# A change to a kernel

A Trainium2 kernel in Tile. Each change is traced through the code before it is run; then its result is given, and at the end why.

## The inputs

From the reference program:

~~~python
D_MODEL = 1024
BATCH = 1
SEQ = 256
DEPTH = 1
N_MEM = 256
D_FF = 2816
NORM_EPS = 1e-6
NEG_INF = -1e30
FORCE_SCORE = 1e4
NSA_HEADS = 8
NSA_GROUPS = 2
NSA_HPG = NSA_HEADS // NSA_GROUPS
NSA_HEAD_DIM = 64
CMP_BLOCK = 32
CMP_STRIDE = 16
CMP_HIDDEN = 256
SEL_BLOCK = 64
SEL_TOPK = 16
WINDOW = 512
WIN_QBLOCK = 128
SEL_QCHUNK = 16
REL_BUCKETS = 32
REL_MAX_DIST = 128
DN_HEADS = 4
DN_HEAD_DIM = 128
DN_CONV = 4
DN_CHUNK = 64
X_HEADS = 4
X_HEAD_DIM = 128
N_BRANCH = 3
NSA_Q = NSA_HEADS * NSA_HEAD_DIM
NSA_KV = NSA_GROUPS * NSA_HEAD_DIM
DN_W = DN_HEADS * DN_HEAD_DIM
X_W = X_HEADS * X_HEAD_DIM
IN_SPLITS = (NSA_Q, 6 * NSA_KV, 3 * NSA_HEADS, 3 * DN_W, DN_HEADS, DN_HEADS, DN_W, X_W)
IN_WIDTH = NSA_Q + 6 * NSA_KV + 3 * NSA_HEADS + 3 * DN_W + 2 * DN_HEADS + DN_W + X_W
DEPTH_2 = 2
D_CONV = D_MODEL // 2
D_POOL = D_MODEL // 2
CONV_K = 31
POOL_WINDOWS = (2, 4, 8, 16)
N_POOL_GROUPS = len(POOL_WINDOWS)
POOL_GROUP = D_POOL // N_POOL_GROUPS
N_BRANCHES = 2
def setup_inputs(seed=0):
    out = dict(first_inputs(seed))
    for name, value in second_inputs(seed + 1).items():
        if name != "x":
            out[name + "_2"] = value
    return out
def setup_inputs(seed=0):
    import zlib
    import numpy as np
    out = dict(_drawn_inputs(seed))
    spreads = {}
    factors = {'ffn1_pre_norm': 2.872,
     'ffn1_post_norm': 4.124,
     'cmp_pos_k': 8.0,
     'dn_out_norm': 3.703,
     'mem_norm': 8.0,
     'mix_post_norm': 4.019,
     'ffn2_pre_norm': 4.852,
     'ffn2_post_norm': 6.469,
     'mixer_norm_g_2': 5.493,
     'b_ada_2': 3.068,
     'conv_b_2': 8.0,
     'conv_ln_g_2': 8.0,
     'conv_ln_b_2': 8.0,
     'b_conv_out_2': 8.0,
     'pool_scale_2': 3.626,
     'ffn_norm_g_2': 3.329,
     'b_router_group_2': 8.0,
     'b_router_expert_2': 8.0}
    for name, (base, spread) in spreads.items():
        noise = np.random.default_rng([zlib.crc32(name.encode()), seed]).standard_normal(out[name].shape)
        drawn = base * np.exp(spread * noise) if base else spread * noise
        out[name] = jnp.asarray(drawn.astype(out[name].dtype))
    for name, factor in factors.items():
        out[name] = (out[name] * factor).astype(out[name].dtype)
    return out
~~~

## The kernel

This version passes the check below. Parts that the changes do not touch are left out, as marked.

~~~python
import ml_dtypes
import numpy as np
from collections import deque
from contextlib import ExitStack
import concourse.bass as bass
import concourse.bacc as bacc
import concourse.tile as tile
from concourse import mybir
from concourse.bass_utils import run_bass_kernel_spmd
F32 = mybir.dt.float32
F32R = mybir.dt.float32r
BF16 = mybir.dt.bfloat16
# ... lines 13 to 15 left out
PSUM = bass.MemoryType.PSUM
T = 256
KD = 8
EPS = 1e-6
def fm(v):
    return np.ascontiguousarray(np.asarray(v).reshape(-1, 128).T)
def blocks(w, order):
# ... lines 23 to 26 left out
    ns = [o[1] for o in order]
    b = w4[ks, ns]
# ... lines 29 to 33 left out
class Packer:
# ... lines 35 to 38 left out
    def add(self, name, arr):
        arr = np.asarray(arr)
        arr = arr.reshape(arr.shape[0], -1)
        if arr.shape[0] < 128:
            arr = np.concatenate([arr, np.zeros((128 - arr.shape[0], arr.shape[1]), np.float32)], 0)
        self.off[name] = (self.width, arr.shape[1])
        self.parts.append(arr)
        self.width += arr.shape[1]
    def array(self):
        return np.ascontiguousarray(np.concatenate(self.parts, 1).astype(np.float32, copy=False))
def pack_ffn(w_gate, w_up, w_down):
    wg = np.asarray(w_gate)
    both = np.concatenate([wg, np.asarray(w_up)], 1)
# ... lines 52 to 56 left out
def bucket(dist):
    exact = 16
    d = np.maximum(dist, 1).astype(np.float32)
    lb = exact + (np.log(d / np.float32(exact)) / np.float32(np.log(128 / exact)) * np.float32(16)).astype(np.int32)
    return np.where(dist < exact, dist, np.minimum(lb, 31))
def const_arrays(base, mix, mixt, mixb):
    base.add("ident", np.eye(128))
    base.add("ones", np.ones((128, 128)))
    base.add("eps", np.full((128, 1), EPS))
    i = np.arange(128)
    same = (i[:, None] // 64) == (i[None, :] // 64)
    mix.add("Amask", ((i[:, None] <= i[None, :]) & same) * 1.0)
    mix.add("Bmask", ((i[:, None] > i[None, :]) & same) * 1.0)
    r, c = i[:, None] % 64, np.arange(64)[None, :]
    mixb.add("identc", (r == c) * 1.0)
    mixb.add("upperc", (r <= c) * 1.0)
# ... lines 73 to 76 left out
    dist = np.arange(384) - 127
    oh = np.zeros((128, 384), np.float32)
    bk = bucket(np.maximum(dist, 0))
    for m in range(384):
        if dist[m] < 0:
            oh[32, m] = 1.0
        else:
            oh[bk[m], m] = 1.0
    mixt.add("onehot", oh)
# ... lines 86 to 94 stand in the diff
MR = 8
YL = 1
LA = 5
MV = 3
TB = 4
NH2 = 10
SB = 2
STB = 1
EX = 11
# ... lines 104 to 121 left out
def pack(inp):
    I = {n: np.asarray(v) for n, v in inp.items()}
    g = {n: Packer() for n in ("base", "pre", "mix", "mixt", "mixb", "l2", "l2b")}
    base, mix = g["base"], g["mix"]
# ... lines 126 to 129 left out
    const_arrays(base, mix, g["mixt"], g["mixb"])
# ... lines 131 to 138 left out
    for base_c in (dn + 512, dn, dn + 1024):
        cols.append(np.arange(base_c, base_c + 512))
    for i in (0, 1, 2, 4):
        cols.append(np.arange(512 + i * 128, 512 + i * 128 + 128))
    for c in range(4):
        cols += [np.arange(c * 64, c * 64 + 64), np.arange((4 + c) * 64, (4 + c) * 64 + 64)]
    cols.append(np.arange(3360, 3872))
    cols.append(np.arange(2848, 3360))
# ... lines 147 to 149 left out
    tk = np.concatenate([np.arange(512 + 3 * 128, 512 + 4 * 128), np.arange(512 + 5 * 128, 512 + 6 * 128),
                         np.arange(1280, 1304), np.arange(2840, 2848)])
    wt = w[:, tk]
# ... lines 153 to 157 left out
    for n in ("nsa", "dn", "mem"):
        wb = I["w_branch_" + n][0]
        if n == "nsa":
            perm = np.concatenate([np.concatenate([np.arange(c * 64, c * 64 + 64), np.arange((4 + c) * 64, (4 + c) * 64 + 64)]) for c in range(4)])
# ... lines 162 to 164 left out
    for n in ("k", "v"):
        w1 = I[f"cmp_{n}_w1"][0]
        d["cw1" + n] = np.ascontiguousarray(w1.reshape(2, 8, 128, 256).transpose(0, 2, 1, 3).reshape(2, 128, 2048))
        w2 = I[f"cmp_{n}_w2"][0].reshape(2, 128, 64).transpose(1, 0, 2)
        if n == "k":
            w2 = np.concatenate([w2, w2], 2)
        mix.add("cw2" + n, w2)
        pos = I["cmp_pos_" + n][0].reshape(16, 2, 64)
        mix.add("pos" + n, pos.transpose(1, 2, 0).reshape(128, 16))
    g["pre"].add("rel", np.concatenate([I["rel_bias"], np.full((1, 8), -1e30, np.float32)], 0))
# ... lines 175 to 192 left out
    for l in range(2):
# ... lines 194 to 209 left out
        pw = q("pool_w").reshape(4, 128, 2, 128).transpose(1, 0, 2, 3)
# ... lines 211 to 218 left out
class Split:
# ... lines 220 to 222 left out
    def __getitem__(self, i):
        if self.parts[i] is None:
# ... lines 225 to 227 left out
            src = self.raw[:, i * hw:(i + 1) * hw]
# ... lines 229 to 239 left out
class Sums:
# ... lines 241 to 245 left out
    def square(self, x):
        sq = self.b.wk.tile([128, T], F32, name="sq", tag=self.b.sq[0], bufs=self.b.sq[1])
        self.b.nc.scalar.activation(sq, x, AF.Square)
        return sq
    def add(self, x):
        self.put(self.square(x))
    def put(self, sq):
        b = self.b
        self.last = b.nc.tensor.matmul(self.ss, lhsT=b.C("ones"), rhs=sq, start=self.i == 0, stop=self.i == self.n - 1)
# ... lines 255 to 271 left out
    def add(self, h):
        b, k = self.b, self.k
        nc = b.nc
        g = b.S(self.gain, k)
        p, q = (self.acc if k == 0 else (b.t1([128, T], "crp"), b.t1([128, T], "crq")))
        nc.scalar.activation(q, h, AF.Square, scale=g)
        nc.vector.scalar_tensor_tensor(p, h, g, self.x[:, k, :], ALU.mult, ALU.mult)
        if k:
            nc.gpsimd.tensor_tensor(self.acc[0], self.acc[0], p, ALU.add)
            nc.vector.tensor_tensor(self.acc[1], self.acc[1], q, ALU.add)
        self.k += 1
    def finish(self):
        self.ps = [self.b.psw([128, T], f"crs{i}") for i in range(2)]
        for i in range(2):
            self.last = self.b.nc.tensor.matmul(self.ps[i], lhsT=self.b.C("ones"), rhs=self.acc[i], start=True, stop=True)
# ... lines 287 to 299 left out
class Body:
    def __init__(self, tc, a, off, es, ring=4, hl=3):
# ... lines 302 to 304 left out
        self.cp = es.enter_context(tc.tile_pool(name="const", bufs=1))
# ... lines 306 to 311 left out
        self.dram = es.enter_context(tc.tile_pool(name="dram", bufs=1, space=bass.MemoryType.DRAM))
        self.tiles = {}
# ... lines 314 to 327 left out
    def phase(self, name, es, n1=6, nw=4, sq=("sq", 2)):
        self.sq = sq
        self.wk = es.enter_context(self.tc.tile_pool(name=name, bufs=2, reuse_waits="tile"))
        self.ps = es.enter_context(self.tc.tile_pool(name=name + "ps", bufs=1, space=PSUM, reuse_waits="tile"))
        self.n1 = n1
        self.nw = nw
    def C(self, name, i=None, n=1):
        t = self.tiles[name]
        return t if i is None else t[:, i:i + n]
# ... lines 337 to 369 left out
    def mm3t(self, out, w, k, n, x, tt, start, stop):
# ... lines 371 to 373 left out
        tk = slice(tt * 128, tt * 128 + 128)
# ... lines 375 to 380 left out
        return self.ps.tile(shape, dt, name=name, tag="w", bufs=self.nw)
# ... lines 382 to 389 left out
        nc.scalar.activation(s, ss_ps, AF.Sqrt, bias=self.C(eps), scale=1.0 / n)
# ... lines 391 to 428 left out
    def half(self, name):
# ... lines 430 to 450 left out
    def ffn_body(self, x, name, u, r, steps, side, mid=None, gap=None, sx=None):
# ... lines 452 to 477 left out
        for j in range(NH):
# ... lines 479 to 488 left out
            sg = self.t1([128, T], "sg")
# ... lines 490 to 524 left out
    def rel_bias(self):
        nc = self.nc
        pr = self.psw([8, 384], "prel")
        oh = self.load(self.a["c_mixt"], 384)
        nc.tensor.matmul(pr, lhsT=self.C("rel")[0:33, :], rhs=oh[0:33, 0:384], start=True, stop=True)
        relr = self.wk.tile([128, 512], F32, name="relr", tag="gr", bufs=2)[0:8, 0:384]
        nc.vector.tensor_copy(relr, pr)
        self.bias = self.dram.tile([8, 384], F32, name="reld")
# ... lines 533 to 540 left out
    def mem_norm(self):
# ... lines 542 to 546 left out
        for k in range(KD):
            u = self.t1([128, T], "u")
# ... lines 549 to 551 left out
    def mem_k(self):
# ... lines 553 to 555 left out
        for sl in range(2):
            w = self.wslot(a["memk"][sl])
            for i in range(2):
                ps = self.psw([128, T], name="mk")
                self.dense(w, i * KD, self.memn, ps)
                nc.scalar.copy(self.mK[:, sl * 2 + i, :], ps)
    def mem_v(self):
        nc, a = self.nc, self.a
        ps = [self.psw([128, 512], name="mv") for _ in range(2)]
# ... lines 565 to 571 left out
        for tt in range(2):
            nc.scalar.copy(self.mV[:, tt, :], ps[tt])
        yield
    def pc(self, shape, name, dt=F32):
        return self.ps.tile(shape, dt, name=name, tag="c", bufs=3)
    def e1(self, shape, name, dt=F32):
        return self.wk.tile(shape, dt, name=name, tag="e1", bufs=3)
    def c4(self, name):
        return self.pc([128, 4, 64], name)
    def h2(self, name):
        return self.wk.tile([128, 4, 64], F32, name=name, tag="h2", bufs=NH2)
    def pn(self, shape, name, dt=F32):
        return self.ps.tile(shape, dt, name=name, tag="n", bufs=2)
# ... lines 585 to 588 left out
    def t4(self, shape, name, dt=F32):
        return self.wk.tile(shape, dt, name=name, tag="t4", bufs=self.n4)
    def t2(self, shape, name, dt=F32):
        return self.wk.tile(shape, dt, name=name, tag="t2", bufs=self.n2)
    def t1(self, shape, name, dt=F32):
        return self.wk.tile(shape, dt, name=name, tag="t1", bufs=self.n1)
    def tr(self, out, in_, ident=None):
        n = in_.shape[0]
        return self.nc.tensor.transpose(out, in_, self.C("ident")[0:n, 0:n])
    def mixer(self, x, r, steps, dbg=None):
        with ExitStack() as es:
            self.phase("mixer", es, nw=3, sq=("g1", 2))
            self.load_consts("mix", self.wk)
            self.load_consts("mixb", self.wk)
            self.n4, self.n2, self.n1 = 8, 6, 3
            self.mixer_body(x, r, steps, dbg)
    def mixer_body(self, x, r, steps, dbg):
        nc, a, C = self.nc, self.a, self.C
# ... lines 607 to 609 left out
        def small(shape, name):
            return wk.tile(shape, F32, name=name, bufs=1)
        ws = [self.split(self.load(a["wtok"][s], 1152), 1152) for s in range(2)]
        V = small([128, 2, 256], "V")
        gab = small([128, 2, 32], "gab")
        ps = [self.psw([128, 288], name="tok") for _ in range(2)]
        for k in range(KD):
            for tt in range(2):
                self.mm3t(ps[tt], ws[k // 4][(k % 4) // 2], (k, k % 2), 288, u, tt, k == 0, k == KD - 1)
        for tt in range(2):
            nc.vector.tensor_copy(gab[:, tt, :], ps[tt][:, 256:288])
            nc.scalar.copy(V[:, tt, :], ps[tt][:, 0:256])
        th = small([128, 2, 28], "th")
        nc.scalar.activation(th[:, :, 0:24], gab[:, :, 0:24], AF.Tanh, scale=0.5)
# ... lines 624 to 630 stand in the diff
        nc.vector.scalar_tensor_tensor(na, z, -1.0, z, ALU.mult, ALU.min)
        ex = small([128, 2, 4], "ex")
        exd = nc.scalar.activation(ex, na, AF.Exp)
        ea = small([128, 4], "ea")
        with self.tc.issue_after(exd.ins):
            nc.scalar.activation(ea, C("alog"), AF.Exp)
        den = small([128, 2, 4], "den")
        nc.vector.tensor_scalar(den, ex, 2.0, None, ALU.add)
        nc.vector.reciprocal(den, den)
        sv = small([128, 2, 4], "sv")
        nc.vector.tensor_tensor(sv, ex, den, ALU.mult)
        s2 = small([128, 2, 4], "s2")
        nc.vector.tensor_tensor(s2, sv, sv, ALU.mult)
        hp = small([128, 2, 4], "hp")
        nc.vector.tensor_scalar(hp, s2, 1.0 / 17, 1.0 / 15, ALU.mult, ALU.add)
        for d in (13, 11, 9, 7, 5, 3, 1):
# ... lines 647 to 653 stand in the diff
        Tb = [self.m4([128, 4, 256], "Tb") for _ in range(2)]
        dap = self.bias[:, :]
        win = a["win"]
        wslots = {}
        def wchunk(ci, name):
            sl = ci // 2
            if sl not in wslots:
                wslots[sl] = self.wslot(win[sl])
            ps = self.psw([128, T], name=name)
# ... lines 663 to 670 stand in the diff
            nc.scalar.activation(y, ps, AF.Copy, scale=C("dnw", ci * 4 + 3))
            for i in (1, 2, 3):
                nc.vector.scalar_tensor_tensor(y[:, i:], ps[:, 0:T - i], C("dnw", ci * 4 + 3 - i), y[:, i:], ALU.mult, ALU.add)
            t = self.t1([128, T], "yt")
            turned = nc.scalar.activation(t, y, AF.Tanh, scale=0.5)
            if ci == TB:
# ... lines 677 to 777 stand in the diff
            X[tt] = self.h2("X")
            nc.vector.transpose(X[tt].rearrange("p h i -> p (h i)"), XT[tt].rearrange("p h i -> p (h i)"))
            XB[tt] = self.t2([128, 4, 128], "XB")
# ... lines 781 to 789 stand in the diff
                Y = self.h2("Y")
                nc.vector.tensor_tensor(Y, prod("py", MT[tt], X[tt]), bc(f"lvl{s}"), ALU.mult)
                if s < 32:
                    nc.vector.tensor_tensor(X[tt], X[tt], prod("px", XT[tt], Y), ALU.subtract)
# ... lines 794 to 843 stand in the diff
        for vi, n in enumerate("kv"):
            F = self.m2([128, 16, 32], "F")
            nc.gpsimd.memset(F[:, :, 30:32], 0.0)
            own = wchunk(12 + vi, "cmp")
            raw = self.e1([128, T], "raw2")
            nc.scalar.copy(raw, own)
            other = self.pn([128, T], "turn")
            nc.tensor.matmul(other[0:64], lhsT=C("ident")[64:128, 64:128], rhs=raw[64:128], start=True, stop=True)
            nc.tensor.matmul(other[64:128], lhsT=C("ident")[0:64, 0:64], rhs=raw[0:64], start=True, stop=True)
            for ps, flip in ((own, 0), (other, 1)):
                for par in range(2):
                    g = par ^ flip
                    pr_ = slice(par * 64, par * 64 + 64)
                    for hf in range(2):
                        src = ps[pr_, hf * 16:hf * 16 + 240].rearrange("p (c j r) -> p j c r", c=15, j=8, r=2)[:, :, :, par]
                        pos = C("pos" + n)[pr_, hf * 8:hf * 8 + 8].unsqueeze(2).to_broadcast([64, 8, 15])
                        nc.vector.tensor_tensor(F[pr_, hf * 8:hf * 8 + 8, g * 15:g * 15 + 15], src, pos, ALU.add)
# ... lines 861 to 868 left out
            nc.scalar.copy(part, pp)
# ... lines 870 to 873 left out
            nc.scalar.activation(tt_, ph, AF.Tanh, scale=0.5)
# ... lines 875 to 877 left out
            for kk in range(2):
                self.tr(pT[:, kk, :], hid[:, kk * 128:kk * 128 + 128])
            hT = self.e1([128, 2, 30], "hT")
            nc.vector.tensor_scalar(hT, pT, 0.5, None, ALU.mult)
            if n == "k":
                pk = self.pn([128, 30], "pkc")
                for kk in range(2):
                    nc.tensor.matmul(pk, lhsT=C("cw2k")[:, kk * 128:kk * 128 + 128], rhs=hT[:, kk, :], start=kk == 0, stop=kk == 1)
                nc.vector.tensor_copy(kcz[0:64, 0, :], pk[0:64, 0:15])
                nc.vector.tensor_copy(kcz[64:128, 1, :], pk[64:128, 15:30])
            else:
                pv = self.pn([15, 2, 64], "pvc")
                for g in range(2):
                    for kk in range(2):
                        nc.tensor.matmul(pv[:, g, :], lhsT=hT[:, kk, g * 15:g * 15 + 15], rhs=C("cw2v")[:, kk * 64:kk * 64 + 64],
                                         start=kk == 0, stop=kk == 1)
                nc.vector.tensor_copy(vc, pv)
        kz = self.m4([128, 2, 2, T], "kz")
        nc.gpsimd.memset(kz, 0.0)
        for br_ in range(2):
            ps = wchunk(14 + br_, "ksw")
            nc.scalar.copy(kz[0:64, br_, 0, :], ps[0:64, :])
            nc.scalar.copy(kz[64:128, br_, 1, :], ps[64:128, :])
# ... lines 901 to 906 left out
        for tt in range(2):
# ... lines 908 to 910 left out
        for tt in range(2):
# ... lines 912 to 915 left out
            mx = small([128, 4, 2], f"cmx{tt}")
            nc.vector.tensor_reduce(mx, lg, AX.X, ALU.max)
            nc.vector.tensor_tensor(lg, lg, mx.unsqueeze(3).to_broadcast([128, 4, 2, nb]), ALU.subtract)
            nc.scalar.activation(lg, lg, AF.Exp)
            sm = small([128, 4, 2], f"csm{tt}")
            nc.vector.tensor_reduce(sm, lg, AX.X, ALU.add)
            nc.vector.reciprocal(sm, sm)
            nc.vector.tensor_tensor(sm, sm, sg[:, tt, 0:8].rearrange("p (a c) -> p c a", a=2), ALU.mult)
# ... lines 924 to 927 left out
        for c in range(4):
            po = self.pn([128, T], "po")
            for tt in range(2):
# ... lines 931 to 933 left out
                if tt == 0:
# ... lines 935 to 938 left out
                    for g in range(2):
                        nc.vector.tensor_tensor(Pv[0][:, :, g, :], pl[0][:, :, g, :],
                                                Tb[g][:, c:c + 1, 127::-1].to_broadcast([128, 2, 128]), ALU.add)
                else:
                    pl, Pg = [], []
                    for b_ in range(2):
# ... lines 945 to 948 left out
                        Pg.append([P2[b_][:, g, :] for g in range(2)])
# ... lines 950 to 956 left out
                for b_, g in grp:
                    nc.scalar.activation(Pg[b_][g], Pg[b_][g], AF.Exp, bias=mx[:, b_, g:g + 1], accum_out=sm[:, b_, g:g + 1])
                nc.vector.reciprocal(sm, sm)
                nc.vector.tensor_tensor(sm, sm, sg[:, tt, 8:24].rearrange("p (b a c) -> p b a c", b=2, a=2)[:, :, :, c], ALU.mult)
# ... lines 961 to 965 left out
                for kt in range(nkt):
                    pT = self.pn([128, 2, 2, 128], "pT")
                    for b_, g in grp:
                        self.tr(pT[:, b_, g, :], Pg[b_][g][:, kt * 128:kt * 128 + 128])
                    t = self.m2([128, 2, 2, 128], "PT")
                    (nc.scalar.copy if kt else nc.vector.tensor_copy)(t, pT)
                    PT.append(t)
                pcT = self.pn([15, 2, 128], "pcT")
                for g in range(2):
                    self.tr(pcT[0:nb, g, :], Pc[:, tt, c, g, 0:nb])
                PcT = self.e1([15, 2, 128], "PcT")
                nc.scalar.copy(PcT[0:nb], pcT[0:nb])
# ... lines 978 to 986 left out
        if dbg:
            dbg("oN", nh.bitcast(F32))
            dbg("oD", dnh.bitcast(F32))
        mh, ml = self.m4([128, 4, T], "mh", F32R), self.m4([128, 4, T], "ml", F32R)
        for h in range(4):
            ps = wchunk(20 + h, "mq")
            qm = self.wk.tile([128, T], F32, name="qm", tag="qm", bufs=3)
            nc.scalar.copy(qm, ps)
# ... lines 995 to 1002 left out
            for tt in range(2):
                nc.scalar.activation(P[:, tt, :], pl[:, tt, :], AF.Exp, bias=mx[:, tt:tt + 1], scale=DN_SCALE, accum_out=sm[:, tt:tt + 1])
# ... lines 1005 to 1008 left out
            for kt in range(2):
                for tt in range(2):
                    self.tr(pT[:, kt, tt * 128:tt * 128 + 128], P[:, tt, kt * 128:kt * 128 + 128])
            PT = self.m2([128, 2, 256], "PTm")
            nc.vector.tensor_copy(PT, pT)
            po = self.pn([128, T], "pom")
            for kt in range(2):
                nc.tensor.matmul(po, lhsT=self.mV[:, kt, h * 128:h * 128 + 128], rhs=PT[:, kt, :], start=kt == 0, stop=kt == 1)
            self.xsplit(po, mh[:, h, :], ml[:, h, :])
# ... lines 1018 to 1032 stand in the diff
            nc.scalar.activation(t, ps, AF.Tanh, scale=0.5)
            nc.vector.scalar_tensor_tensor(z4[:, h, :], t, 1.0, ps, ALU.add, ALU.mult)
# ... lines 1035 to 1048 stand in the diff
            G = [self.wk.tile([128, 4, T], F32, name="G", tag="G", bufs=4) for _ in range(2)]
            for c2 in range(4):
                w = self.wslot(a["wbg"][bi * 4 + c2])
                for i in range(2):
                    ps = self.psw([128, T], name="bg")
                    self.dense(w, i * KD, u, ps)
                    nc.scalar.activation(G[c2 // 2][:, (c2 % 2) * 2 + i, :], ps, AF.Tanh, scale=0.5)
            return G
        def branch(n, G, xs):
            for sl in range(2):
                wb = self.wslot(a["wb_" + n][sl])
                for i in range(4):
                    ps = self.psw([128, T], name="br")
# ... lines 1062 to 1073 left out
        for sl, i, t in branch("dn", G1, (dnh, dnl)):
            nc.vector.tensor_tensor(t, t, G0[sl][:, i, :], ALU.add)
            mg.append(t)
        mgh = [self.t4([128, 4, T], "mgh", F32R) for _ in range(2)]
        mgl = [self.t4([128, 4, T], "mgl", F32R) for _ in range(2)]
        for ci in range(KD):
            h_, l_ = mgh[ci // 4][:, ci % 4, :], mgl[ci // 4][:, ci % 4, :]
            nc.scalar.mul(h_, mg[ci], 0.5)
            nc.vector.scalar_tensor_tensor(l_, mg[ci], 0.5, h_.bitcast(F32), ALU.mult, ALU.subtract)
# ... lines 1083 to 1085 left out
        for sl in range(4):
            w = self.wslot(a["wout"][sl])
            ps = (self.pc if sl < 2 else self.pn)([128, 2, T], "ho")
            for i in range(2):
                for k in range(KD):
                    self.mm3(ps[:, i, :], w, i * KD + k, (mgh[k // 4], mgl[k // 4]), k % 4, k == 0, k == KD - 1)
                hs.append(ps[:, i, :])
# ... lines 1093 to 1099 left out
    def ada(self, l):
        nc, a, C = self.nc, self.a, self.C
# ... lines 1102 to 1104 left out
        for r in range(3):
            acc = self.wk.tile([128, 2048], F32, name="adaacc", tag="adaacc", bufs=1)
            for k in range(KD):
                w = self.load(a[f"ada{l}"][r * KD + k])
                for h in range(2):
                    c = slice(h * 1024, h * 1024 + 1024)
# ... lines 1111 to 1117 left out
            for b in range(4):
                nc.tensor.matmul(ps[b * 32:b * 32 + 32], lhsT=C("ones")[:, 0:32], rhs=acc[:, b * 512:b * 512 + 512], start=True, stop=True)
            row = self.wk.tile([128, 512], F32, name="row", tag="row", bufs=1)
            nc.scalar.copy(row, ps)
            pt = self.psw([128, 4, 128], "adat")
            for j in range(4):
                self.tr(pt[:, j, :], row[:, j * 128:j * 128 + 128])
            nc.vector.tensor_copy(mod[:, r * 16:r * 16 + 16].rearrange("p (b j) -> p j b", j=4), pt[:, :, 0:128:32])
# ... lines 1126 to 1139 left out
    def mixer2(self, x, l, r, dbg=None):
        with ExitStack() as es:
            self.soon = es.enter_context(self.tc.tile_pool(name=f"l{l}early", bufs=2, reuse_waits="tile"))
# ... lines 1143 to 1148 left out
        return self.ps.tile(shape, F32, name=name, tag="x4", bufs=4)
    def mixer2_body(self, x, l, r, dbg):
        nc, a, C, wk = self.nc, self.a, self.C, self.wk
# ... lines 1152 to 1159 left out
        def chunk(ci, name, alloc=self.psw):
# ... lines 1161 to 1189 left out
        for c in range(4):
            pg = chunk(2 * c, "cg")
# ... lines 1192 to 1201 left out
                nc.tensor.matmul(mu, lhsT=C("ones"), rhs=acc[:, c, :], start=c == 0, stop=c == 3)
        def spread():
            ss = self.psw([128, T], "vss")
            for c in range(4):
                nc.vector.scalar_tensor_tensor(acc[:, c, :], mu, -1.0 / 512, acc[:, c, :], ALU.mult, ALU.add)
                sq = wk.tile([128, T], F32, name="sq", tag="sq", bufs=2)
                nc.scalar.activation(sq, acc[:, c, :], AF.Square)
                nc.tensor.matmul(ss, lhsT=C("ones"), rhs=sq, start=c == 0, stop=c == 3)
            return ss
        for ci in range(16):
# ... lines 1212 to 1231 left out
        def norm():
# ... lines 1233 to 1237 left out
            for c in range(4):
# ... lines 1239 to 1241 left out
                cl.parts.append(self.soon.tile([128, T], F32R, name="cl", tag="cacc", bufs=4))
# ... lines 1243 to 1247 left out
        ln = norm()
# ... lines 1249 to 1279 left out
        for j, ci in enumerate(order):
# ... lines 1281 to 1307 left out
        def route(n):
            for tt in range(2):
                tk = slice(tt * 128, tt * 128 + 128)
                turned = self.tr(xt[tt][n // 4][:, n % 4, :], x[:, n, tk])
            for tt in range(2):
                tk = slice(tt * 128, tt * 128 + 128)
# ... lines 1314 to 1330 left out
        nc, C = self.nc, self.C
        self.wra = C("wr")
        ps = self.psw([128, 36], "crow")
# ... lines 1334 to 1337 left out
        nc.vector.tensor_tensor(self.crow, ps, C("br"), ALU.add)
        w = self.wra.rearrange("p (k n) -> p k n", n=36)
        nc.vector.tensor_tensor(w, w, C(f"modA{l}", 8, 8).unsqueeze(2).to_broadcast([128, KD, 36]), ALU.mult)
    def router(self, rp, xt, s4, l):
        nc, C = self.nc, self.C
# ... lines 1343 to 1352 left out
        nc.scalar.activation(r, r, AF.Sqrt, bias=C("eps"), scale=1.0 / 1024)
        nc.vector.reciprocal(r, r)
        lg = sm([128, 2, 36])
        for tt in range(2):
# ... lines 1357 to 1363 left out
        gl = lg[:, :, 0:4]
        el = lg[:, :, 4:36].rearrange("p t (g j) -> p t g j", g=4)
        def first(v, m, n):
# ... lines 1367 to 1370 left out
            t, t2, o = sw(sh), sm(sh[:-1]), sm(sh)
# ... lines 1372 to 1379 left out
        def groups():
# ... lines 1381 to 1385 left out
            dg, eg, pg = sm([128, 2, 4]), sm([128, 2, 4]), sm([128, 2])
# ... lines 1387 to 1410 left out
        ohg, eg, pg = done["g"]
# ... lines 1412 to 1415 left out
        pk = self.psw([128, 2, 32], "rank")
# ... lines 1417 to 1422 left out
        def rest():
            nc.vector.tensor_reduce(pg, eg, AX.X, ALU.add)
            nc.vector.reciprocal(pg, pg)
            e2, w1, w2 = sm([128, 2, 4]), sm([128, 2, 4]), sm([128, 2, 4])
# ... lines 1427 to 1434 left out
            c4 = cov.rearrange("p t (g j) -> p t g j", g=4)
# ... lines 1436 to 1451 left out
        for tt in range(2):
# ... lines 1453 to 1464 left out
    def moe_body(self, x, l, nxt, st):
        nc, a, C, wk = self.nc, self.a, self.C, self.wk
# ... lines 1467 to 1486 left out
        def up(p):
# ... lines 1488 to 1496 left out
            pt = self.psw([128, 256 + NE], "sT")
# ... lines 1498 to 1506 left out
            sg = self.t1([128, T], "sg")
# ... lines 1508 to 1511 left out
        def dn(p, ST, cw, ac):
            wd = [self.load(a[f"edn{l}"][p, q]) for q in range(4)]
            pt = self.psw([128, 2, 128], "aT")
# ... lines 1515 to 1570 left out
        sq = []
        for q in last:
            old, sq = sq, []
# ... lines 1574 to 1582 left out
    def sums(self, name, keepwarm=0):
        return Sums(self, KD, name, keepwarm=keepwarm)
    def overflow(self, x, l):
        nc, a, C, wk = self.nc, self.a, self.C, self.wk
        rv = nc.values_load(self.cmi[0:1, 0:1], min_val=0, max_val=512)
        with self.tc.If(rv > CAP):
# ... lines 1589 to 1598 left out
            for e in range(32):
# ... lines 1600 to 1607 left out
                ro = wk.tile([128, T], F32, name="ovrow", tag="Xe", bufs=4)
                nc.vector.tensor_copy(ro, pr_)
                at = []
                for j in range(2):
                    pu = self.psw([128, 2, T], "ovu")
# ... lines 1613 to 1616 left out
                    sg = wk.tile([128, T], F32, name="ovs", tag="Xe", bufs=4)
# ... lines 1618 to 1628 left out
        nc, C = self.nc, self.C
# ... lines 1630 to 1703 left out
~~~

## The check

Each version is built for the chip and then run in the instruction-level simulator with its race detector on. The run must end, and the outputs must be finite and agree with the reference within bounds. A version can fail by a data race, a semaphore race, a deadlock, NaN or inf, wrong values, a read of memory that it has not written, or a refusal by the build. The simulator fills memory that was never written with NaN and refuses most reads of bytes that still belong to an earlier tile. Tile gives a tile its slot at its first write; tiles of one tag take their slots in the order in which the code first writes them, while other ready work may be reordered; a deadlock over slots is found when the kernel is built.

## Change 1, to the kernel above

~~~diff
--- before.py
+++ after.py
@@ -86,9 +86,7 @@
     mix.add("sel32", (i[:, None] % 32 == np.arange(32)[None, :]) * 1.0)
     mix.add("hasblk", (i >= 31)[:, None] * 1.0)
     base.add("eps4", np.full((128, 1), 4 * EPS))
-    oc = np.zeros((128, 15), np.float32)
-    oc[:, 7] = 1.0
-    mix.add("onecol", oc)
+    mix.add("half", (i[:, None] // 64 == np.arange(2)[None, :]) * 1.0)
 DN_SCALE = 128 ** -0.5
 CAP = 32
 NE = 128 // CAP
@@ -624,7 +622,6 @@
         nc.scalar.activation(th[:, :, 24:28], gab[:, :, 28:32], AF.Tanh, scale=0.5)
         sg = small([128, 2, 28], "sgate")
         nc.vector.tensor_scalar(sg, th, 0.5, 0.5, ALU.mult, ALU.add)
-        beta = sg[:, :, 24:28]
         z = small([128, 2, 4], "z")
         nc.vector.tensor_tensor(z, gab[:, :, 24:28], C("dtb").unsqueeze(1).to_broadcast([128, 2, 4]), ALU.add)
         na = small([128, 2, 4], "na")
@@ -647,7 +644,9 @@
             nc.vector.tensor_tensor(hp, hp, s2, ALU.mult)
             nc.vector.tensor_scalar(hp, hp, 1.0 / d, None, ALU.add)
         nc.vector.tensor_tensor(hp, hp, sv, ALU.mult)
-        ld = small([128, 2, 4], "ld")
+        bl = small([128, 2, 2, 4], "bl")
+        nc.vector.tensor_copy(bl[:, 0], sg[:, :, 24:28])
+        ld = bl[:, 1]
         nc.vector.tensor_scalar(z, z, 0.0, None, ALU.max)
         nc.vector.scalar_tensor_tensor(ld, hp, 2.0, z, ALU.mult, ALU.add)
         nc.vector.scalar_tensor_tensor(ld, ld, -1.0, ea.unsqueeze(1).to_broadcast([128, 2, 4]), ALU.mult, ALU.mult)
@@ -663,8 +662,7 @@
             self.dense(wslots[sl], (ci % 2) * KD, u, ps)
             return ps
         self.share = SM
-        kq = self.t4([128, 4, T], "dk"), self.t4([128, 4, T], "dq")
-        dv = self.t4([128, 4, T], "dv")
+        dk, dq, dv = (self.t4([128, 2, 4, 2, 64], n) for n in ("dk", "dq", "dv"))
         for ci in range(12):
             ps = wchunk(ci, "dn")
             y = self.t1([128, T], "y")
@@ -677,101 +675,109 @@
                 with self.tc.issue_after(turned.ins):
                     for g in range(2):
                         nc.sync.dma_start(Tb[g], bass.AP(tensor=dap.tensor, offset=dap.offset + g * 1536, ap=[[1, 128], [384, 4], [1, 256]]))
-            dst = (kq + (dv,))[ci // 4][:, ci % 4, :]
-            nc.vector.scalar_tensor_tensor(dst, t, 1.0, y, ALU.add, ALU.mult)
-        pr = self.pc([128, 2, 4], "kss")
-        for h in range(4):
-            sq = self.t1([128, T], "sqk")
-            nc.scalar.activation(sq, kq[0][:, h, :], AF.Square)
-            for tt in range(2):
-                nc.tensor.matmul(pr[:, tt, h:h + 1], lhsT=sq[:, tt * 128:tt * 128 + 128], rhs=C("ones")[:, 0:1], start=True, stop=True)
+            dst = (dk, dq, dv)[ci // 4][:, ci % 4 // 2, :, ci % 2, :]
+            chunks = lambda v: v.rearrange("p (n i) -> p n i", i=64)
+            nc.vector.scalar_tensor_tensor(dst, chunks(t), 1.0, chunks(y), ALU.add, ALU.mult)
+        HP = [(i, slice(i * 64, i * 64 + 64)) for i in range(2)]
+        bc = lambda n: C(n).unsqueeze(1).to_broadcast([128, 4, 64])
+        over = lambda v, n: v.unsqueeze(2).to_broadcast([128, 4, n])
+        def toks(tt, cp):
+            return slice(tt * 128 + cp * 64, tt * 128 + cp * 64 + 64)
+        def idx(i):
+            return i // 2, i % 2
+        pr = self.pc([128, 2, 2, 2, 2], "bln")
+        for cp, c in HP:
+            for hp, b in HP:
+                for kind in range(2):
+                    nc.tensor.matmul(pr[b, kind, :, :, cp], lhsT=C("ident")[c, c], rhs=bl[c, kind, :, hp::2], start=True, stop=True)
+        bn, ln = small([128, 2, 4], "bn"), small([128, 2, 4], "ln")
+        nc.vector.tensor_copy(bn, pr[:, 0].rearrange("p t h c -> p t (h c)"))
+        nc.vector.tensor_copy(ln, pr[:, 1].rearrange("p t h c -> p t (h c)"))
+        kss, qss = self.pc([128, 2, 4], "kss"), self.pc([128, 2, 4], "qss")
+        for src, ps in ((dk, kss), (dq, qss)):
+            for h in (0, 2, 1, 3):
+                sq = self.t1([128, T], "sqk")
+                nc.scalar.activation(sq.rearrange("p (n i) -> p n i", i=64), src[:, h // 2, :, h % 2, :], AF.Square)
+                for tt in range(2):
+                    for cp in range(2):
+                        i = h // 2 * 2 + cp
+                        nc.tensor.matmul(ps[HP[h % 2][1], tt, i:i + 1], lhsT=sq[:, toks(tt, cp)], rhs=C("ones")[:, 0:1], start=True, stop=True)
         rk = small([128, 2, 4], "rk")
-        nc.scalar.activation(rk, pr, AF.Sqrt, bias=C("eps4"), scale=1.0)
+        nc.scalar.activation(rk, kss, AF.Sqrt, bias=C("eps4"), scale=1.0)
         nc.vector.reciprocal(rk, rk)
-        pr = self.pc([4, T], "qss")
-        for h in range(4):
-            sq = self.t1([128, T], "sqq")
-            nc.scalar.activation(sq, kq[1][:, h, :], AF.Square)
-            nc.tensor.matmul(pr, lhsT=C("onecol")[:, 7 - h:11 - h], rhs=sq, start=h == 0, stop=h == 3)
-        qss = small([4, T], "qss")
-        nc.vector.tensor_scalar(qss, pr, 128 * EPS, 512 * EPS * EPS, ALU.mult, ALU.add)
-        dk, dq = kq
-        if dbg:
-            dbg("dk", dk); dbg("dq", dq); dbg("ld", ld); dbg("beta", sg)
-        gct, bk = small([128, 2, 12], "gct"), small([128, 2, 4], "bk")
-        nc.vector.tensor_tensor(bk, beta, rk, ALU.mult)
-        rU = []
-        bc = lambda n: C(n).unsqueeze(1).to_broadcast([128, 4, 64])
-        Ald = []
+        qn = small([128, 2, 4], "qn")
+        nc.vector.tensor_scalar(qn, qss, 128 * EPS, 512 * EPS * EPS, ALU.mult, ALU.add)
+        pg = self.pc([128, 2, 8], "pg")
+        nc.tensor.matmul(pg[:, 0], lhsT=C("Amask"), rhs=ln.rearrange("p t i -> p (t i)"), start=True, stop=True)
+        nc.tensor.matmul(pg[:, 1], lhsT=C("Bmask"), rhs=ln.rearrange("p t i -> p (t i)"), start=True, stop=True)
+        ge = small([128, 2, 2, 4], "ge")
+        nc.scalar.activation(ge.rearrange("p a t i -> p a (t i)"), pg, AF.Exp)
+        bk, gk, gl, hb = (small([128, 2, 4], n) for n in ("bk", "gk", "gl", "hb"))
+        nc.vector.tensor_scalar(hb, bn, 0.5, None, ALU.mult)
+        nc.vector.tensor_tensor(bk, bn, rk, ALU.mult)
+        nc.vector.tensor_tensor(gk, ge[:, 0], bk, ALU.mult)
+        nc.vector.tensor_tensor(gl, ge[:, 1], rk, ALU.mult)
+        Ald, rU = [], []
         for tt in range(2):
-            A4 = self.t2([128, 4, 128], "A4")
-            for h in range(4):
-                nc.gpsimd.tensor_scalar(A4[:, h, :], C("Amask"), ld[:, tt, h:h + 1], None, ALU.mult)
-            Ald.append(A4)
-            pg = self.pc([128, 8], "pg")
-            nc.tensor.matmul(pg[:, 0:4], lhsT=C("Amask"), rhs=ld[:, tt, :], start=True, stop=True)
-            nc.tensor.matmul(pg[:, 4:8], lhsT=C("Bmask"), rhs=ld[:, tt, :], start=True, stop=True)
-            nc.scalar.activation(gct[:, tt, 0:8], pg, AF.Exp)
-            nc.vector.tensor_tensor(gct[:, tt, 8:12], gct[:, tt, 0:4], bk[:, tt, :], ALU.mult)
-            nc.vector.tensor_tensor(gct[:, tt, 4:8], gct[:, tt, 4:8], rk[:, tt, :], ALU.mult)
+            Ald.append(self.h2("A4"))
+            nc.gpsimd.tensor_tensor(Ald[tt], bc("upperc"), over(ln[:, tt], 64), ALU.mult)
+        for tt in range(2):
             rU.append(self.h2("rU"))
-            nc.gpsimd.tensor_tensor(rU[tt], bc("upperc"), rk[:, tt, :].unsqueeze(2).to_broadcast([128, 4, 64]), ALU.mult)
-        hb = small([128, 2, 4], "hb")
-        nc.vector.tensor_scalar(hb, beta, 0.5, None, ALU.mult)
-        pb = self.pc([4, T], "pb")
-        for tt in range(2):
-            self.tr(pb[:, tt * 128:tt * 128 + 128], bk[:, tt, :])
-        br = small([4, T], "br")
+            nc.gpsimd.tensor_tensor(rU[tt], bc("upperc"), over(rk[:, tt], 64), ALU.mult)
+        pb = self.pc([8, 128], "pb")
+        self.tr(pb, bk.rearrange("p t i -> p (t i)"))
+        br = small([8, 128], "br")
         nc.scalar.copy(br, pb)
         kb, kd, vb = self.t4([128, 2, 4, 128], "kb"), self.t4([128, 2, 4, 128], "kd"), self.t4([128, 2, 4, 128], "vb")
-        qd = self.t4([128, 4, T], "qd")
+        qd = self.t4([128, 2, 4, 2, 64], "qd")
         qkT = self.wk.tile([128, 2, 4, 64], F32, name="qkT", bufs=1)
-        egl = small([128, 4, 4], "egl")
+        egl = small([128, 2, 4, 2], "egl")
         XT, X, MT, XB = [None] * 2, [None] * 2, [None] * 2, [None] * 2
-        BLK = [(c, slice(c * 64, c * 64 + 64)) for c in range(2)]
         for tt in range(2):
-            tk = slice(tt * 128, tt * 128 + 128)
-            pk = self.pc([128, 4, 128], "pk")
-            for h in range(4):
-                self.tr(pk[:, h, :], dk[:, h, tk])
-            for h in range(4):
-                nc.scalar.activation(kb[:, tt, h, :], pk[:, h, :], AF.Copy, scale=gct[:, tt, 8 + h:9 + h])
-                nc.vector.tensor_scalar(kd[:, tt, h, :], pk[:, h, :], gct[:, tt, 4 + h:5 + h], None, ALU.mult)
-            pv = self.pc([128, 4, 128], "pv")
-            for h in range(4):
-                self.tr(pv[:, h, :], dv[:, h, tk])
-            for h in range(4):
-                nc.scalar.activation(vb[:, tt, h, :], pv[:, h, :], AF.Copy, scale=hb[:, tt, h:h + 1])
-            pgb = self.pc([128, 4, 128], "pgb")
-            nc.tensor.matmul(pgb, lhsT=C("ones"), rhs=Ald[tt], start=True, stop=True)
-            eg = self.t2([128, 4, 128], "eg")
+            def turn(v, name):
+                ps = self.pc([128, 4, 128], name)
+                for i in range(4):
+                    h2, cp = idx(i)
+                    self.tr(ps[:, i, :], v[:, h2, 2 * tt + cp].rearrange("p a i -> p (a i)"))
+                return ps
+            pk = turn(dk, "pk")
+            for i in range(4):
+                nc.scalar.activation(kb[:, tt, i, :], pk[:, i, :], AF.Copy, scale=gk[:, tt, i:i + 1])
+            nc.vector.tensor_tensor(kd[:, tt], pk, over(gl[:, tt], 128), ALU.mult)
+            pv = turn(dv, "pv")
+            for i in range(4):
+                nc.scalar.activation(vb[:, tt, i, :], pv[:, i, :], AF.Copy, scale=hb[:, tt, i:i + 1])
+            pgb = self.pc([128, 4, 2, 64], "pgb")
+            for hp, b in HP:
+                nc.tensor.matmul(pgb[:, :, hp, :], lhsT=C("half")[:, hp:hp + 1].to_broadcast([128, 128]), rhs=Ald[tt], start=True, stop=True)
+            eg = self.t2([128, 4, 2, 64], "eg")
             nc.scalar.activation(eg, pgb, AF.Exp)
-            nc.gpsimd.tensor_copy(egl[:, :, 2 * tt:2 * tt + 2], eg.rearrange("p h (c i) -> p h c i", c=2)[:, :, :, 63])
-            nc.vector.tensor_tensor(qd[:, :, tk], dq[:, :, tk], eg, ALU.mult)
+            nc.gpsimd.tensor_copy(egl[:, tt].rearrange("p i a -> p (i a)"), eg.rearrange("p i a t -> p (i a) t")[:, :, 63])
+            two = lambda v: v.rearrange("p b c a i -> p b (c a i)")
+            nc.vector.tensor_tensor(two(qd[:, :, 2 * tt:2 * tt + 2]), two(dq[:, :, 2 * tt:2 * tt + 2]),
+                                    eg.rearrange("p (b c) a i -> p b (c a i)", b=2), ALU.mult)
             pd = self.c4("pd")
-            for c, b in BLK:
-                nc.tensor.matmul(pd[b], lhsT=C("Bmask")[:, b], rhs=Ald[tt][:, :, b], start=True, stop=True)
+            nc.tensor.matmul(pd, lhsT=C("Bmask"), rhs=Ald[tt], start=True, stop=True)
             ET = self.h2("ET")
             nc.scalar.activation(ET, pd, AF.Exp)
             EI = self.h2("EI")
             nc.gpsimd.tensor_tensor(EI, ET, rU[tt], ALU.mult)
-            pq = self.c4("pq")
-            for h in range(4):
-                for c, b in BLK:
-                    nc.tensor.matmul(pq[b, h, :], lhsT=dk[:, h, tk][:, b], rhs=dq[:, h, tk][:, b], start=True, stop=True)
-            nc.vector.tensor_tensor(qkT[:, tt, :, :], EI, pq, ALU.mult)
+            def pairs(name, v):
+                ps = self.c4(name)
+                for i in range(4):
+                    h2, cp = idx(i)
+                    for hp, b in HP:
+                        nc.tensor.matmul(ps[b, i, :], lhsT=dk[:, h2, 2 * tt + cp, hp, :], rhs=v[:, h2, 2 * tt + cp, hp, :], start=True, stop=True)
+                return ps
+            nc.vector.tensor_tensor(qkT[:, tt, :, :], EI, pairs("pq", dq), ALU.mult)
             pbb = self.c4("pbb")
-            for h in range(4):
-                for c, b in BLK:
-                    nc.tensor.matmul(pbb[b, h, :], lhsT=C("ident")[0:4, h:h + 1].to_broadcast([4, 64]), rhs=br[:, tk][:, b], start=True, stop=True)
+            for i in range(4):
+                for hp, b in HP:
+                    nc.tensor.matmul(pbb[b, i, :], lhsT=C("ident")[0:8, tt * 4 + i:tt * 4 + i + 1].to_broadcast([8, 64]), rhs=br[:, b], start=True, stop=True)
             nc.vector.tensor_tensor(ET, EI, bc("strictc"), ALU.mult)
             nc.vector.tensor_tensor(ET, ET, pbb, ALU.mult)
-            pkk = self.c4("pkk")
-            for h in range(4):
-                for c, b in BLK:
-                    nc.tensor.matmul(pkk[b, h, :], lhsT=dk[:, h, tk][:, b], rhs=dk[:, h, tk][:, b], start=True, stop=True)
             MT[tt] = self.h2("MT")
-            nc.vector.tensor_tensor(MT[tt], ET, pkk, ALU.mult)
+            nc.vector.tensor_tensor(MT[tt], ET, pairs("pkk", dk), ALU.mult)
             XT[tt] = self.h2("XT")
             nc.gpsimd.tensor_tensor(XT[tt], MT[tt], bc("lvl1T"), ALU.mult)
             nc.gpsimd.tensor_tensor(XT[tt], bc("identc"), XT[tt], ALU.subtract)
@@ -781,9 +787,9 @@
             nc.gpsimd.memset(XB[tt], 0.0)
         def prod(name, w, v):
             ps = self.c4(name)
-            for h in range(4):
-                for c, b in BLK:
-                    nc.tensor.matmul(ps[b, h, :], lhsT=w[b, h, :], rhs=v[b, h, :], start=True, stop=True)
+            for i in range(4):
+                for hp, b in HP:
+                    nc.tensor.matmul(ps[b, i, :], lhsT=w[b, i, :], rhs=v[b, i, :], start=True, stop=True)
             return ps
         for s in (2, 4, 8, 16, 32):
             for tt in range(2):
@@ -794,50 +800,58 @@
                     nc.vector.transpose(XT[tt].rearrange("p h i -> p (h i)"), X[tt].rearrange("p h i -> p (h i)"))
                 else:
                     pt = prod("pt", Y, XT[tt])
-                    for c, b in BLK:
+                    for hp, b in HP:
                         nc.vector.tensor_tensor(XB[tt][b, :, b], XT[tt][b], pt[b], ALU.subtract)
         uu, w2 = self.t4([128, 2, 4, 128], "uu"), self.t4([128, 2, 4, 128], "w2")
         for tt in range(2):
             pu = self.pc([128, 4, 128], "pu")
-            for h in range(4):
-                nc.tensor.matmul(pu[:, h, :], lhsT=XB[tt][:, h, :], rhs=vb[:, tt, h, :], start=True, stop=True)
+            for i in range(4):
+                nc.tensor.matmul(pu[:, i, :], lhsT=XB[tt][:, i, :], rhs=vb[:, tt, i, :], start=True, stop=True)
             nc.scalar.copy(uu[:, tt], pu)
             pw = self.pc([128, 4, 128], "pw")
-            for h in range(4):
-                nc.tensor.matmul(pw[:, h, :], lhsT=kb[:, tt, h, :], rhs=XB[tt][:, h, :], start=True, stop=True)
+            for i in range(4):
+                nc.tensor.matmul(pw[:, i, :], lhsT=kb[:, tt, i, :], rhs=XB[tt][:, i, :], start=True, stop=True)
             nc.scalar.copy(w2[:, tt], pw)
-        oT = self.t4([128, 4, T], "oT")
+        on = self.t4([128, 4, 2, 128], "on")
+        so = small([128, 2, 4], "so")
         state = None
         for n in range(4):
-            tt, hf = n // 2, n % 2
-            b = slice(hf * 64, hf * 64 + 64)
+            tt, cp = n // 2, n % 2
+            u_ = uu[:, tt, cp::2, :]
             if state is None:
-                vn = uu[:, tt]
+                vn = u_
             else:
-                p1 = self.pc([128, 4, 128], "p1")
+                p1 = self.pc([128, 2, 128], "p1")
                 for h in range(4):
-                    nc.tensor.matmul(p1[b, h, :], lhsT=w2[:, tt, h, b], rhs=state[:, h, :], start=True, stop=True)
-                vn = self.t2([128, 4, 128], "vn")
-                nc.vector.tensor_tensor(vn[b], uu[b, tt], p1[b], ALU.subtract)
-            p2 = self.pc([128, 4, 64], "p2")
+                    h2, hp = idx(h)
+                    nc.tensor.matmul(p1[HP[hp][1], h2, :], lhsT=w2[:, tt, h2 * 2 + cp, HP[hp][1]], rhs=state[:, h, :], start=True, stop=True)
+                vn = self.t1([128, 2, 128], "vn")
+                nc.vector.tensor_tensor(vn, u_, p1, ALU.subtract)
+            p2 = self.pc([128, 2, 128], "p2")
+            if state is not None:
+                for h in range(4):
+                    h2, hp = idx(h)
+                    nc.tensor.matmul(p2[HP[hp][1], h2, :], lhsT=qd[:, h2, n, hp, :], rhs=state[:, h, :], start=True, stop=False)
             for h in range(4):
-                if state is not None:
-                    nc.tensor.matmul(p2[:, h, :], lhsT=state[:, h, :], rhs=qd[:, h, n * 64:n * 64 + 64], start=True, stop=False)
-                nc.tensor.matmul(p2[:, h, :], lhsT=vn[b, h, :], rhs=qkT[b, tt, h, :], start=state is None, stop=True)
-            nc.scalar.copy(oT[:, :, n * 64:n * 64 + 64], p2)
+                h2, hp = idx(h)
+                b = HP[hp][1]
+                nc.tensor.matmul(p2[b, h2, :], lhsT=qkT[b, tt, h2 * 2 + cp, :], rhs=vn[b, h2, :], start=state is None, stop=True)
+            nc.scalar.copy(on[:, n], p2)
+            for h2 in range(2):
+                sq = self.t1([128, 128], "sqo")
+                nc.scalar.activation(sq, on[:, n, h2, :], AF.Square, accum_out=so[:, tt, h2 * 2 + cp:h2 * 2 + cp + 1])
             if n < 3:
-                p3 = self.pc([128, 4, 128], "p3")
-                for h in range(4):
-                    nc.tensor.matmul(p3[:, h, :], lhsT=kd[b, tt, h, :], rhs=vn[b, h, :], start=True, stop=True)
                 ns = self.t2([128, 4, 128], "state")
-                if state is None:
-                    nc.vector.tensor_copy(ns, p3)
-                else:
-                    for h in range(4):
-                        nc.vector.scalar_tensor_tensor(ns[:, h, :], state[:, h, :], egl[:, h, n:n + 1], p3[:, h, :], ALU.mult, ALU.add)
+                for hp, b in HP:
+                    p3 = self.pc([128, 2, 128], "p3")
+                    for h2 in range(2):
+                        nc.tensor.matmul(p3[:, h2, :], lhsT=kd[b, tt, h2 * 2 + cp, :], rhs=vn[b, h2, :], start=True, stop=True)
+                    if state is None:
+                        nc.vector.tensor_copy(ns[:, hp::2, :], p3)
+                    else:
+                        for h2 in range(2):
+                            nc.vector.scalar_tensor_tensor(ns[:, 2 * h2 + hp, :], state[:, 2 * h2 + hp, :], egl[:, tt, h2 * 2 + cp, hp:hp + 1], p3[:, h2, :], ALU.mult, ALU.add)
                 state = ns
-        if dbg:
-            dbg("oT", oT)
         kcz = small([128, 2, 15], "kcz")
         nc.vector.memset(kcz, 0.0)
         vc = small([15, 2, 64], "vc")
@@ -1018,15 +1032,12 @@
         if dbg:
             dbg("oM", mh.bitcast(F32))
         z4 = self.t4([128, 4, T], "z4")
-        pso = self.pc([4, T], "pso")
-        for h in range(4):
-            sq = self.t1([128, T], "sqo")
-            nc.scalar.activation(sq, oT[:, h, :], AF.Square)
-            nc.tensor.matmul(pso, lhsT=C("onecol")[:, 7 - h:11 - h], rhs=sq, start=h == 0, stop=h == 3)
-        ro = self.t1([4, T], "ro")
-        nc.vector.scalar_tensor_tensor(ro, pso, 1.0 / 128, qss, ALU.mult, ALU.add)
+        ro = small([128, 2, 4], "ro")
+        nc.vector.scalar_tensor_tensor(ro, so, 1.0 / 128, qn, ALU.mult, ALU.add)
         nc.scalar.activation(ro, ro, AF.Sqrt)
         nc.vector.reciprocal(ro, ro)
+        for n in range(4):
+            nc.vector.tensor_tensor(on[:, n], on[:, n], ro[:, n // 2, n % 2::2].unsqueeze(2).to_broadcast([128, 2, 128]), ALU.mult)
         for h in range(4):
             ps = wchunk(24 + h, "zc")
             t = self.wk.tile([128, T], F32, name="zt", tag="g1", bufs=2)
@@ -1035,14 +1046,12 @@
         dnh, dnl = self.t4([128, 4, T], "dnh", F32R), self.t4([128, 4, T], "dnl", F32R)
         for h in range(4):
             nc.vector.tensor_scalar(z4[:, h, :], z4[:, h, :], C("dn_out_norm"), 0.5, ALU.mult, ALU.mult)
-            nc.gpsimd.tensor_tensor(z4[:, h, :], z4[:, h, :], oT[:, h, :], ALU.mult)
         for h2 in range(2):
-            rb = self.pc([128, 2, T], "rbo")
-            for j in range(2):
-                h = h2 * 2 + j
-                nc.tensor.matmul(rb[:, j, :], lhsT=C("ident")[0:4, h:h + 1].to_broadcast([4, 128]), rhs=ro, start=True, stop=True)
+            pt = self.pc([128, 2, T], "pto")
+            for n in range(4):
+                self.tr(pt[:, :, n * 64:n * 64 + 64], on[:, n, h2, :])
             tgt = z4[:, h2 * 2:h2 * 2 + 2, :]
-            nc.vector.tensor_tensor(tgt, tgt, rb, ALU.mult)
+            nc.vector.tensor_tensor(tgt, tgt, pt, ALU.mult)
             self.xsplit(tgt, dnh[:, h2 * 2:h2 * 2 + 2, :], dnl[:, h2 * 2:h2 * 2 + 2, :])
         self.share = SG
         def gates(bi):
~~~

### Trace

1. Inventory, in diff order.
   - Constants: `onecol` (15 columns) goes and `half` (2 columns) enters `mix`.
   - Gates: `beta` goes. `bl` [128,2,2,4] holds beta and `ld`.
   - Projections: `dk, dq, dv` become [128,2,4,2,64] on tag t4.
   - Preparation: `bln`, `kss`, `qss`, `pg`, `pb` use tag "c" (3 banks). `A4` moves from t2 to h2.
   - Per-tt loop: `turn`, `pgb` via `half`, one `pd` matmul, `pairs`, `pbb`.
   - `prod`, `pu`, `pw`: renamed indices.
   - Recurrence: `p1`, `p2`, `p3` become [128,2,128]. `vn` goes to t1. `on` replaces `oT`, and `so` holds sums of squares.
   - Tail: `ro` becomes [128,2,4], and `pto` holds transposes.

2. Layout. `dst = (dk, dq, dv)[ci // 4][:, ci % 4 // 2, :, ci % 2, :]` gives head h = 2·h2+hp. For ci=0 that is (0,0), for ci=6 (1,0) in `dq`, for ci=11 (1,1) in `dv`. `chunks(t)` is [128,4,64], the same shape as `dst`. The token layout becomes partition hp·64+pos and column i = 2·h2+cp, with chunk n = 2·tt+cp.

3. `bln`. Does it permute correctly? For cp=1, hp=0, `lhsT=C("ident")[64:128,64:128]` and `rhs=bl[64:128, kind, :, 0::2]` write `pr[0:64, kind, :, :, 1]`, both sides [64,2,2]. So row pos receives token 64+pos of heads 0 and 2. The four (cp,hp) pairs fill every element of both kinds. Each matmul has start and stop, so cleared bits cost nothing. `bl[:, 0]` is written by the copy and `bl[:, 1]` through `ld`. Nothing is unwritten.

4. `kss`/`qss`. h=0 writes rows 0:64, columns 0,1; h=2 rows 0:64, columns 2,3; h=1 and h=3 write rows 64:128. With tt in 0,1 this is all of [128,2,4]. Tag "c" then has bln, kss, qss; `pg` is the fourth and waits for bln's two copies, which precede it and do not need `pg`. No cycle.

5. Decays. `pg[:, 0]` is [128,8] against `ln` flattened to [128,8]. Amask and Bmask are block-diagonal in halves of 64, which are now heads. `gk` = exp(cumulative)·bk and `gl` = exp(tail)·rk, as columns 8:12 and 4:8 of `gct` were. `half` broadcast to [128,128] sums the partitions of half hp of `Ald`, giving the cumulative decay in `pgb[:, :, hp, :]`: 4·2·64 = 512 fp32, exactly one bank. The second start keeps the first half's data.

6. `pd` with the whole Bmask on [128,4,64] equals the earlier two blocks, since cross-half mask entries are zero. `egl` takes t=63 of each (i,a): 8 values per tt. `two(...)` merges c,a,i with strides 128,64,1, giving [128,2,256]; `eg` viewed as `(b c)` has b=h2, c=cp. These agree.

7. `pb` is [8,128] and `br` row tt·4+i. `ident[0:8, tt*4+i]` selects that row, with maximum index 7. `pairs` contracts 128 features for one (h2,n,hp) and writes [64,64] at rows hp·64. Correct.

8. Do the h2 slots deadlock? Order: A4 ×2, rU ×2, then ET, EI, MT, XT, X for tt=0 make nine, and ET1 is the tenth. EI1 can take A4_0's slot, whose last readers are tt=0's `pgb` and `pd`, both earlier. MT1 follows A4_1 in the same way, or takes rU0, ET0 or EI0. Six (MT, XT, X twice) stay live, leaving four for Y. This closes.

9. t4 sizes stay 1024 fp32: dk, dq, dv, kb, kd, vb, qd, uu make eight; w2 and `on` follow the ends of dk/dv/dq, as w2 and `oT` did. In t1 (3 slots) a trip holds `vn` plus two `sqo`, which are freed after their own activation. No circular wait.

10. Recurrence operands. n=1: tt=0, cp=1; `u_ = uu[:, 0, 1::2, :]` is [128,2,128]. For h=3, `p1[64:128, 1, :]` uses `w2[:, 0, 3, 64:128]` and `state[:, 3, :]`. `p3` for hp writes `ns[:, hp::2, :]`, that is heads hp and hp+2. These indices hold.

11. `p2`. Are the accumulation groups still closed one at a time? The old loop issued the start and its partner back to back per head. The new code runs a first loop, `... rhs=state[:, h, :], start=True, stop=False)`, for h=0..3, then a second with `start=state is None`.
   - n=0: state is None, so there is one start per head with stop. Right.
   - n=1: h=0 starts on rows 0:64, columns 0:128, setting bits. h=1 starts on rows 64:128, same columns. h=2 starts on rows 0:64, columns 128:256. By the Trainium skill's PSUM page, a first matmul clears the written bits of the whole 2 KiB bank over the quadrants it writes, data kept. `p2` is 1 KiB in one bank, so h=2 clears h=0's bits on quadrants 0 and 1. h=3 clears h=1's on quadrants 2 and 3.
   - Second loop: h=0 has start False on cleared bits, so it overwrites, and q·state for head 0 is lost. Head 1 likewise. Heads 2 and 3 have bits set and add correctly.
   - n=3: the same.

12. Could an order rescue it? The second loop needs `vn`, which needs `p1`; nothing makes h=0's second matmul run before h=2's start. TensorE matmuls complete in issue order, and the printed order is all four starts first. Even if the scheduler moved them, no printed line pairs them.

13. Consequence. On the chip `on[:, n]` for heads 0 and 1 in n=1,2,3 would hold only the intra-chunk term: finite, initialised, inside its tile. `so` then normalises the wrong vector, and the error goes through `dnh` into the branch sum. The state update uses `vn` and `p3`, so it stays right.

14. Tail. `ro` = so/128 + qn, both indexed (tt,i), all eight columns of `so` written. `pto`: `on[:, n, h2, :]` transposed gives columns (hp,pos), placed at `pt[:, :, n*64:n*64+64]`, heads 2·h2+hp, matching `z4`. The output is [128,2,64] against a 128-wide input; the element counts agree. Whether the builder compares shapes here is not visible.

15. Weighing. The `p2` loss is met on the printed order and raises no hardware error. It drops the cross-chunk contribution of two of four heads on 192 of 256 tokens. A shape refusal in `pto` is less likely. The forecast is finite but wrong outputs.

Verdict before the run: it gives wrong values (chance of passing: 6 in 100).

### Result

The version failed with a data race.

~~~text
PsumBankConflict: PSUM bank conflict (core 0): PE WRITE(bln_3441) and the earlier PE WRITE(bln_3441) both use PSUM bank 3, partitions 0-31, and nothing orders them: the earlier instruction is PE instruction #2128 and engine PE is only synchronized with PE instructions through #2054. PSUM collision: two Tensor Engine matmuls from different row tiles (stationary operands at SBUF partitions 0 and 64, tiling mode 64x64) write the same PSUM bank quadrant (partitions 0-63 and 0-63) without ordering. The PE array runs different row tiles of one tiling mode concurrently; on trn2 this is NRT error 1004 (PSUM_COLLISION) at 4 or more fp32 columns per matmul and silently wrong sums at 1-2 columns.
Prior Instruction I-3443 :  PE Matmult out=[dt.float32@bln_3441_set+8:[[16, 64], [2, 4]]] in=[dt.float32@bl_2973_set+8:[[16, 64], [2, 4]], dt.float32@c_base_66_set+8:[[266, 64], [1, 64]]] start_tensor_calc=True stop_tensor_calc=True tile_size=(64, 64) tile_position=(0, 0) 
Current Instruction I-3446 :  PE Matmult out=[dt.float32@bln_3441_set+1:[[16, 64], [2, 4]]] in=[dt.float32@bl_2973_set+1024:[[16, 64], [2, 4]], dt.float32@c_base_66_set+17096:[[266, 64], [1, 64]]] start_tensor_calc=True stop_tensor_calc=True tile_size=(64, 64) tile_position=(64, 0) 
~~~

## Trying a fix

The message sets two `bln` matmuls against each other in bank 3, partitions 0-31. Prior I-3443 writes offset +8 (kind 1, cp 0, hp 0) from tile position (0, 0); current I-3446 writes offset +1 (kind 0, cp 1, hp 0) from (64, 0). The added line slices both operands by `c`, so `cp` picks the row tile while `b` keeps the output on rows 0:64. Nothing orders the two row tiles. A repair must give both the same rows: contracting all 128 with `C("ident")[:, c]` selects the same tokens and keeps one bank. The 64-row products in `prod` and `p2` write disjoint quadrants, and the two `p3` tiles are separate banks. Step 11's `p2` fault stands behind this one, so each head's two matmuls must be adjacent.

~~~diff
--- before.py
+++ after.py
@@ -690,5 +690,5 @@
             for hp, b in HP:
                 for kind in range(2):
-                    nc.tensor.matmul(pr[b, kind, :, :, cp], lhsT=C("ident")[c, c], rhs=bl[c, kind, :, hp::2], start=True, stop=True)
+                    nc.tensor.matmul(pr[b, kind, :, :, cp], lhsT=C("ident")[:, c], rhs=bl[:, kind, :, hp::2], start=True, stop=True)
         bn, ln = small([128, 2, 4], "bn"), small([128, 2, 4], "ln")
         nc.vector.tensor_copy(bn, pr[:, 0].rearrange("p t h c -> p t (h c)"))
@@ -829,11 +829,9 @@
                 nc.vector.tensor_tensor(vn, u_, p1, ALU.subtract)
             p2 = self.pc([128, 2, 128], "p2")
-            if state is not None:
-                for h in range(4):
-                    h2, hp = idx(h)
-                    nc.tensor.matmul(p2[HP[hp][1], h2, :], lhsT=qd[:, h2, n, hp, :], rhs=state[:, h, :], start=True, stop=False)
             for h in range(4):
                 h2, hp = idx(h)
                 b = HP[hp][1]
+                if state is not None:
+                    nc.tensor.matmul(p2[b, h2, :], lhsT=qd[:, h2, n, hp, :], rhs=state[:, h, :], start=True, stop=False)
                 nc.tensor.matmul(p2[b, h2, :], lhsT=qkT[b, tt, h2 * 2 + cp, :], rhs=vn[b, h2, :], start=state is None, stop=True)
             nc.scalar.copy(on[:, n], p2)
~~~

All eight `bln` matmuls now contract from row 0, and the zeros of `ident` meet only written, finite values of `bl`. In `p2` head 0 finishes before head 2 clears the shared quadrants, and head 1 before head 3; the stored sums remain. No tile or slot is added. The remaining risk is the alternation of 128-row and 64-row matmuls in `p2`, which the old kernel also had, or a later fault that the early stop hid. Chance of passing: 86 in 100.

The patched version passed the check.

The run confirms that the patched version meets no bank conflict and stays within bounds; it was not run on a chip. The `bln` hunk cures the race. The `p2` hunk was not tested alone. It gives up starting all four `qd` products ahead of those that need `vn`. "A repair must give both the same rows" is false: separate banks would do. "must be adjacent" is too: while each head keeps its own start, head 0 need only close before head 2 starts, and head 1 before head 3.

## Why change 1 failed

The rule goes by bank and quadrant, not by word. The message states it and the Trainium skill's PSUM page agrees: different row tiles may not write one bank and quadrant at once, and software must order them. Each matmul here writes 2·2 = 4 fp32 columns, so a chip would likely report error 1004; that was not run.

Before the change no such gather existed: `beta` and `ld` were used by token. The 64-row products over `BLK` sliced operands and output by the same `b`, which kept row tiles in separate quadrants.

For `p2` the skill's zero-region rule decides: a start clears the written bits of its whole bank in the quadrants it writes, so an open group there loses its partial sum. The old loop closed each head before the next start.

The trace in hindsight. Step 3 visited the place and closed it with "Each matmul has start and stop, so cleared bits cost nothing." It checked the permutation and the written bits, and did not ask whether PE matmuls into one tile are ordered among themselves. Reading `C("ident")[c, c]` as K=64 operands at partitions 0 and 64, against the shared output rows `b`, would have shown two row tiles in one bank. In the printed kernel `other[0:64]` and `other[64:128]` also come from two row tiles, but they are apart by quadrant.

Step 12 leaned on matmuls completing in issue order, which holds for its point about `p2`; it does not keep row tiles from writing concurrently.

The run stopped at `bln` before the `p2` fault of step 11 could show. Step 15 and the verdict therefore ranked a later fault first.

To carry over. When a change splits a contraction into partition halves, list for each PSUM tile the start partition of every stationary operand and the output quadrants: two row tiles of one tiling mode that reach one bank and quadrant need separate banks or quadrants, a wait or an explicit drain, or contractions that share one row tile, such as the full-height one, even when they write different columns.
